# A change to a kernel

A Trainium2 kernel in Tile. Each change is traced through the code before it is run; then its result is given, and at the end why.

## The inputs

From the reference program:

~~~python
D_MODEL = 1024
BATCH = 1
SEQ = 1024
DEPTH = 1
DEC_BATCH = 8
DEC_SEQ = 8
PAST_LEN = 8192
PAGE_SIZE = 128
MIX_WIDTH = D_MODEL
W_A = MIX_WIDTH // 4
W_B = MIX_WIDTH // 4
W_C = MIX_WIDTH // 4
W_D = MIX_WIDTH - W_A - W_B - W_C
CONV_W = 4
RG_HEADS = 4
RG_HD = W_A // RG_HEADS
RG_C = 8.0
SSD_HEAD_DIM = 64
SSD_HEADS = W_B // SSD_HEAD_DIM
SSD_GROUPS = 2
SSD_STATE = 64
SSD_CHUNK = 64
SSD_BC = SSD_GROUPS * SSD_STATE
SSD_CONV_CH = W_B + 2 * SSD_BC
GDN_HEAD_DIM = 64
GDN_HEADS = W_C // GDN_HEAD_DIM
GDN_CHUNK = 64
GDN_CONV_CH = 3 * W_C
S5_GROUP = 16
S5_GROUPS = W_D // S5_GROUP
S5_STATE = 64
ALPHA = (2.0 * DEPTH) ** 0.25
BETA_OUT = (8.0 * DEPTH) ** -0.25
IN_SPLITS = (W_A, W_A,
             SSD_CONV_CH, SSD_HEADS, W_B,
             GDN_CONV_CH, GDN_HEADS, GDN_HEADS, W_C,
             W_D, W_D)
IN_COLS = sum(IN_SPLITS)
kernel_name = "hybrid_rglru_ssd_gdn_s5_step"
F32 = jnp.float32
_first_inputs = setup_inputs
_narrow_inputs = setup_inputs
~~~

The reference program's inputs, by name, type and shape:

~~~text
x_prompt: float32 [1, 1024, 1024]
x_sample: float32 [8, 8, 1024]
cache_rglru_conv: float32 [1, 8, 3, 256]
state_rglru: float32 [1, 8, 256]
cache_ssd_conv: float32 [1, 8, 3, 512]
state_ssd: float32 [1, 8, 4, 64, 64]
cache_gdn_conv: float32 [1, 8, 3, 768]
state_gdn: float32 [1, 8, 4, 64, 64]
state_s5_re: float32 [1, 8, 16, 64]
state_s5_im: float32 [1, 8, 16, 64]
w_in: float32 [1, 1024, 2828]
w_out: float32 [1, 1024, 1024]
ln_g: float32 [1, 1024]
ln_b: float32 [1, 1024]
rg_conv_w: float32 [1, 4, 256]
rg_conv_b: float32 [1, 256]
rg_gate_a_w: float32 [1, 4, 64, 64]
rg_gate_a_b: float32 [1, 256]
rg_gate_x_w: float32 [1, 4, 64, 64]
rg_gate_x_b: float32 [1, 256]
rg_lambda: float32 [1, 256]
ssd_conv_w: float32 [1, 4, 512]
ssd_conv_b: float32 [1, 512]
ssd_dt_bias: float32 [1, 4]
ssd_a_log: float32 [1, 4]
ssd_d: float32 [1, 4]
ssd_norm_w: float32 [1, 256]
gdn_conv_w: float32 [1, 4, 768]
gdn_conv_b: float32 [1, 768]
gdn_dt_bias: float32 [1, 4]
gdn_a_log: float32 [1, 4]
gdn_norm_w: float32 [1, 64]
s5_lambda_re: float32 [1, 16, 64]
s5_lambda_im: float32 [1, 16, 64]
s5_log_dt: float32 [1, 16]
s5_b_re: float32 [1, 16, 64, 16]
s5_b_im: float32 [1, 16, 64, 16]
s5_c_re: float32 [1, 16, 16, 64]
s5_c_im: float32 [1, 16, 16, 64]
s5_d: float32 [1, 256]
s5_glu_w: float32 [1, 256, 256]
s5_glu_b: float32 [1, 256]
~~~

## The kernel

This version passes the check below. Parts that the changes do not touch are left out, as marked.

~~~python
import math
from contextlib import ExitStack
import concourse.bass as bass
import concourse.tile as tile
from concourse import mybir
from concourse._compat import with_exitstack
F32 = mybir.dt.float32
F32R = mybir.dt.float32r
F16 = mybir.dt.float16
BF = mybir.dt.bfloat16
I32 = mybir.dt.int32
AF = mybir.ActivationFunctionType
OP = mybir.AluOpType
# ... lines 14 to 16 left out
P = 128
NP = 1024
NS = 64
T = NP + NS
CL = NP + 88
SW = CL + 3
NB = 8
ALPHA = 2.0 ** 0.25
BLOCKS = ((0, 320), (320, 704), (704, 1088))
C_AX, C_AG, C_XBC, C_DT, C_BG, C_QKV, C_BD, C_CG, C_DU, C_DG = (
    0, 256, 512, 1024, 1028, 1284, 2052, 2060, 2316, 2572)
def seqs(ap):
    return ap.rearrange("p (b e) -> p b e", e=11)
def toks(ap):
    return ap.rearrange("p (b e) -> p b e", e=8)
@with_exitstack
def hybrid_step(ctx, tc, I, O, dbg=None):
    nc = tc.nc
    mm = nc.tensor.matmul
    tr = nc.tensor.transpose
    act = nc.scalar.activation
    V = nc.vector
    G = nc.gpsimd
    tt, ts, stt = V.tensor_tensor, V.tensor_scalar, V.scalar_tensor_tensor
    I = {k: v[0] if k not in ("x_prompt", "x_sample") else v for k, v in I.items()}
    con = ctx.enter_context(tc.tile_pool(name="con", bufs=1))
    xp = ctx.enter_context(tc.tile_pool(name="xp", bufs=1))
    wp = ctx.enter_context(tc.tile_pool(name="wp", bufs=3))
    sm = ctx.enter_context(tc.tile_pool(name="sm", bufs=8))
# ... lines 46 to 51 stand in the diff
    uid = [0]
    def nm(s):
        uid[0] += 1
        return f"{s}_{uid[0]}"
# ... lines 56 to 61 stand in the diff
        return bp.tile([P, 256], dt, name=nm(name), tag="t")
    def tmp2(name="u", dt=F32):
        return bp.tile([P, 512], dt, name=nm(name), tag="u", bufs=1)
    def small(shape, dt=F32, name="m"):
        n = 4 * math.prod(shape[1:])
        return sm.tile(shape, dt, name=nm(name), tag="m%d" % n, bufs={144: 5, 72: 1, 64: 4, 48: 2}.get(n, 8))
    def bank(name="p", tag="b"):
        return pm.tile([P, 512], F32, name=nm(name), tag=tag)
    def run(g):
        for _ in g:
            pass
    def merge(*streams):
        live = [[g, 0.0, w] for g, w in streams]
        while live:
            e = min(live, key=lambda e: e[1] / e[2])
            try:
                c = next(e[0])
                e[1] += c
                yield c
            except StopIteration:
                live.remove(e)
    def dump(name, ap):
        if dbg is not None and name in dbg:
# ... lines 85 to 87 left out
    def row(a):
        return a.rearrange("(o d) -> o d", o=1)
    xs2 = I["x_sample"].rearrange("b j d -> (b j) d")
    xp2 = I["x_prompt"][0]
    def load_x(i, x):
        n = NS if i == 0 else P
        nc.sync.dma_start(x[:n, :1024], xs2 if i == 0 else xp2[P * (i - 1):P * i])
        return x, n
    w_in = I["w_in"].rearrange("(k p) e -> p k e", p=P)
    def load_w(parts, kn=4, pool=None):
# ... lines 98 to 102 left out
        for k0 in range(0, 8, kn):
            wr = wp.tile([P, 536], F32, name=nm("wr"), tag="wr", bufs=2)
# ... lines 105 to 110 left out
                hv_, lv = (wp.tile([P, 536], F32R, name=nm(t), tag=t)[:, :kn * n].rearrange("p (k n) -> p k n", k=kn) for t in ("wh", "wl"))
# ... lines 112 to 119 left out
    G.iota(it, pattern=[[1, P]], base=0, channel_multiplier=-1)
# ... lines 121 to 123 left out
    ts(idf, it, 0, None, op0=OP.is_equal)
    xh = xp.tile([P, 8, T], F32R, name="xh", tag="xh")
    xl = xp.tile([P, 8, T], F32R, name="xl", tag="xl")
    for i in range(9):
        x, n = load_x(i, strip(cs, name="x"))
        c0 = 0 if i == 0 else NS + P * (i - 1)
        for q in range(2):
            px = bank("px")
            pv = px.rearrange("p (k t) -> p k t", k=4)
            for k in range(4):
                kk = 4 * q + k
# ... lines 135 to 141 stand in the diff
    idb = const([P, P], BF, "idb")
    V.tensor_copy(idb, idf)
# ... lines 144 to 157 stand in the diff
    ts(negp, tri, -1.0, 1e30, op0=OP.add, op1=OP.mult)
    ts(negs, tris[:NS, :NS], -1.0, 1e30, op0=OP.add, op1=OP.mult)
# ... lines 160 to 162 left out
    for l in range(6):
# ... lines 164 to 166 left out
        nb = P // (2 * m)
        G.affine_select(v, v, pattern=[[-2 * m, nb], [0, m]], compare_op=OP.is_ge, fill=0.0, base=-m, channel_multiplier=1)
        G.affine_select(v, v, pattern=[[2 * m, nb], [0, m]], compare_op=OP.is_ge, fill=0.0, base=2 * m - 1, channel_multiplier=-1)
# ... lines 170 to 179 left out
    mexp = const([P, 4], F32, "mexp")
# ... lines 181 to 185 left out
    at = [0]
# ... lines 187 to 190 left out
    for key, k in (("gdn_conv_w", 6), ("ssd_conv_w", 4)):
        add_rows(key, I[key].rearrange("j (t c) -> (j t) c", c=P), 4 * k)
    for key, k in (("gdn_conv_b", 6), ("ssd_conv_b", 4), ("rg_gate_a_b", 2), ("rg_gate_x_b", 2), ("s5_glu_b", 2)):
        add_rows(key, I[key].rearrange("(t c) -> t c", c=P), k)
    rows["gdn_norm_w"] = at[0]
    for hh in range(2):
# ... lines 197 to 200 left out
    for key in ("rg_conv_b", "rg_lambda", "ssd_norm_w"):
# ... lines 202 to 208 left out
    def col(key, i):
        return pcol[:, rows[key] + i:rows[key] + i + 1]
    hv = const([P, 20], F32, "hv")
    for i, key in enumerate(("ssd_dt_bias", "gdn_dt_bias", "ssd_a_log", "gdn_a_log", "ssd_d")):
        G.dma_start(hv[:, 4 * i:4 * i + 4], row(I[key]).to_broadcast([P, 4]))
    nega = const([P, 8], F32, "nega")
# ... lines 215 to 232 left out
        ps = pg.tile([P, 512], F32, name=nm("pg"), tag="g")
# ... lines 234 to 239 left out
    def gemm_ch(c0, evac):
        w = load_w([(c0, c0 + P)])
        for a, b in BLOCKS:
            gemm_block(w, a, b, evac)
            yield 3.7
    flip = [0]
    def copy_out(dst, src):
        flip[0] ^= 1
        if flip[0]:
            act(dst, src, AF.Copy)
        else:
            V.tensor_copy(dst, src)
# ... lines 252 to 255 left out
        def evac(a, b, o):
            if a == 0:
                copy_out(seqs(s[:, 1027:SW])[:, :, 3:11], toks(o[:, :NS]))
                copy_out(s[:, 3:3 + b - NS], o[:, NS:])
            else:
                copy_out(s[:, 3 + a - NS:3 + b - NS], o)
# ... lines 262 to 278 left out
    def new_tails():
        return tmp("tails")[:, :162].rearrange("p (t e) -> p t e", e=27)
    def store_tails(gt, nt, oi):
        t = 0
        while t < nt:
            n = min(4, nt - t)
            pt = bank("pt")
            for j in range(n):
                tr(pt[:27, j * P:(j + 1) * P], gt[:, t + j], idf)
            o = tmp2("tl")
            copy_out(o[:27, :n * P], pt[:27, :n * P])
            nc.sync.dma_start(O[oi][0, 0, :, t * P:(t + n) * P], o[0:3, :n * P])
            nc.sync.dma_start(O[oi + 8][0].rearrange("b r c -> (b r) c")[:, t * P:(t + n) * P], o[3:27, :n * P])
            t += n
# ... lines 293 to 298 left out
        act(u, ab, AF.Exp, scale=-1.0)
        ts(nx, x, 0.0, None, op0=OP.max)
        ts(ab, u, 2.0, None, op0=OP.add)
# ... lines 302 to 313 left out
        xc = small([P, n], name="xc")
# ... lines 315 to 342 left out
    raw = const([P, 9, 12], F32, "raw")
# ... lines 344 to 348 left out
            ps = pg.tile([P, 512], F32, name=nm("pg"), tag="g")
# ... lines 350 to 360 left out
    def decays(x, bias, na):
        xb = small([P, 9, 4], name="xb")
        tt(xb, x, bias.rearrange("p (o h) -> p o h", o=1).to_broadcast([P, 9, 4]), OP.add)
        d = softplus(xb.rearrange("p a b -> p (a b)"), 36)
        dt = const([P, 9, 4], F32, "dt")
        V.tensor_copy(dt.rearrange("p a b -> p (a b)"), d)
        da = small([P, 9, 4], name="da")
        tt(da, dt, na.rearrange("p (o h) -> p o h", o=1).to_broadcast([P, 9, 4]), OP.mult)
        daf = da.rearrange("p a b -> p (a b)")
        ps = bank("ac")
        mm(ps[:, 4:36], tri, daf[:, 4:36], start=True, stop=True)
        mm(ps[:, 0:4], tris, daf[:, 0:4], start=True, stop=True)
        mm(ps[:, 44:76], ones, daf[:, 4:36], start=True, stop=True)
        mm(ps[:, 40:44], seqm, daf[:, 0:4], start=True, stop=True)
        ac = const([P, 9, 4], F32, "ac")
        acf = ac.rearrange("p a b -> p (a b)")
        V.tensor_copy(acf, ps[:, 0:36])
        nac = const([P, 9, 4], F32, "nac")
        nacf = nac.rearrange("p a b -> p (a b)")
        ts(nacf, acf, -1.0, None, op0=OP.mult)
        ea = const([P, 9, 4], F32, "ea")
        act(ea, ac, AF.Exp)
        el = const([P, 9, 4], F32, "el")
        act(el.rearrange("p a b -> p (a b)"), ps[:, 40:76], AF.Exp)
        ed = const([P, 9, 4], F32, "ed")
        tt(ed.rearrange("p a b -> p (a b)"), ps[:, 40:76], nacf, OP.add)
        act(ed, ed, AF.Exp)
        return dt, ac, nac, ea, el, ed
    def chunk_cols(ti):
        return (0, NS) if ti == 0 else (NS + P * (ti - 1), P)
# ... lines 391 to 394 left out
    def s5(dp):
        def dk(name):
            return dp.tile([P, 512], F32, name=nm(name), tag="k", bufs=4)
        def dt_(name):
            return dp.tile([P, 512], F32, name=nm(name), tag="w", bufs=4)
# ... lines 400 to 410 left out
        for j, key in enumerate(("s5_lambda_re", "s5_lambda_im")):
            a = tmp("s5r")
            nc.scalar.dma_start(a[:8, :P], I[key].rearrange("(q g) n -> q (g n)", g=2))
            tr(pk[:, 8 * j:8 * j + 8], a[:8, :P], idf[:8, :8])
        a = tmp("s5r")
# ... lines 416 to 422 stand in the diff
        pwr = bk[:, 256:384].rearrange("p (r q s) -> p r q s", r=2, q=8)
        pwa = bk[:, 384:512].rearrange("p (r q s) -> p r q s", r=2, q=8)
        bl = dk("bl")
        br = [bl[:, j * P:(j + 1) * P].rearrange("p (q j) -> p q j", j=16) for j in range(2)]
        for j, key in enumerate(("s5_b_re", "s5_b_im")):
            nc.scalar.dma_start(br[j], I[key].rearrange("(q g) n j -> (g n) q j", g=2))
        lr, li = lam[:, 0:8], lam[:, 8:16]
        dt = small([P, 8], name="dt")
        exp_fine(dt, lam[:, 16:24], 8)
        lrd = small([P, 8], name="lrd")
# ... lines 433 to 441 stand in the diff
        k = small([P, 8], name="k")
        ts(k, ang, 1.0 / (2 * math.pi), magic, op0=OP.mult, op1=OP.add)
        ts(k, k, -magic, None, op0=OP.add)
# ... lines 445 to 450 left out
        stt(rr, k, -c3, rr, OP.mult, OP.add)
        lim = 3.1415925
        rc = small([P, 8], name="rc")
        ts(rc, rr, math.pi / 2, None, op0=OP.add)
        ts(k, rc, math.pi, -2 * math.pi, op0=OP.is_gt, op1=OP.mult)
# ... lines 456 to 465 stand in the diff
        tt(pw[:, 1, 1], un[:, 1], mag, OP.mult)
        def pr2(t, a, b):
            return t[:, 0, a:b], t[:, 1, a:b]
        am = small([P, 8], name="am")
        ts(am, pw[:, 0, 1], -1.0, None, op0=OP.add)
# ... lines 471 to 490 left out
        for r_ in range(2):
            for s in range(8):
                G.tensor_copy(pwr[:, r_, :, s], pw[:, r_, 7 - s])
            V.tensor_copy(pwa[:, r_].rearrange("p q s -> p s q"), pw[:, r_, 1:9])
        u2 = small([P, 2, 8], name="u2")
# ... lines 496 to 502 stand in the diff
        nr = small([P, 8], name="nr")
        tt(nr, sq[:, 0], sq[:, 1], OP.add)
        ts(nr, nr, -0.5, 1.5, op0=OP.mult, op1=OP.add)
        for j in range(2):
            tt(u8[:, j], u8[:, j], nr, OP.mult)
# ... lines 508 to 510 left out
        for j, key in enumerate(("s5_c_re", "s5_c_im")):
# ... lines 512 to 517 left out
        drow = tmp("drow")
        nc.scalar.dma_start(drow, row(I["s5_d"]).to_broadcast([P, 256]))
        kk = dk("kk")
        kst, dm = kk[:, :256], kk[:, 256:]
        G.affine_select(dm.rearrange("p (g i) -> p g i", i=16), drow.rearrange("p (g i) -> p g i", i=16), pattern=[[0, 16], [1, 16]],
# ... lines 523 to 536 stand in the diff
            q0 = 4 * hf
            ab = strip(dp, name="ab")[:, :1024].rearrange("p (r q s j) -> p r q s j", r=2, q=4, s=8)
            pe = [pwr[:, r_, q0:q0 + 4].unsqueeze(3).to_broadcast([P, 4, 8, 16]) for r_ in range(2)]
            be = [bb[:, r_, q0:q0 + 4].unsqueeze(2).to_broadcast([P, 4, 8, 16]) for r_ in range(2)]
# ... lines 541 to 548 left out
            for g in range(2):
                sl = slice(g * 64, (g + 1) * 64)
# ... lines 551 to 556 left out
        def lags(hf):
            tz = strip(dp, name="tz")[:, :1024].rearrange("p (g t i) -> p g t i", g=8, t=8)
            for tp in range(2):
                pt = bank("tz")
# ... lines 561 to 659 left out
        pt = bank("sf")
# ... lines 661 to 679 left out
    def gammas(wk, ti, ac, nac, heads, ptag, stag, bufs):
        n = NS if ti == 0 else P
        pr_ = bank("gam", ptag)
        pv = pr_[:n, :4 * n].rearrange("p (h t) -> p h t", h=4)
        neg = negs if ti == 0 else negp
        mm(pv, idb[:n, :n], neg.unsqueeze(1).to_broadcast([n, 4, n]), start=True, stop=False)
        for j, h in enumerate(heads):
            mm(pv[:, j], ac[:n, ti, h:h + 1].to_broadcast([n, n]), idf[:n, :n], start=False, stop=(j == 3), is_transpose=True)
        g = wk.tile([P, 4, P], F32, name=nm("gam"), tag=stag, bufs=bufs)
        for j, h in enumerate(heads):
            act(g[:n, j, :n], pv[:, j], AF.Exp, bias=nac[:n, ti, h:h + 1])
        return g
    def h4(z):
        return z.rearrange("p (h d) -> p h d", h=4)
    HO = (0, 2, 1, 3)
    def gdn(wk, up, q, k, v):
        def r1(name, tag="r", bufs=4):
# ... lines 697 to 703 stand in the diff
        nea = const([P, 9, 4], F32, "nea")
        ts(nea, ea, -1.0, None, op0=OP.mult)
        def norms(tiles):
            ps = bank("ssq")
            pv = ps[:, :36].rearrange("p (c h) -> p c h", h=4)
            for hp, s in enumerate(tiles):
                z = strip(cc, name="sq")
                act(z[:, :T], s[:, :T], AF.Square)
                for ti in range(9):
                    c0, n = chunk_cols(ti)
# ... lines 714 to 725 left out
        ts(rq8, rq, 0.125, None, op0=OP.mult)
        S = const([P, 2, P], F32, "S")
        V.memset(S, 0.0)
        def prep(ti):
            c0, n = chunk_cols(ti)
# ... lines 731 to 741 left out
            kd = r1("kd", "vk", 4)
            G.tensor_tensor(h4(kd[:n]), h4(kh[:n]), bc(ed[:n, ti], 64), OP.mult)
            pT = bank("khT", "i")
            for hp in range(2):
                tr(pT[:, hp * n:(hp + 1) * n], kh[:n, hp * P:(hp + 1) * P], idf[:n, :n])
# ... lines 747 to 755 stand in the diff
                for hp in range(2):
                    for hh in range(2):
                        sl = slice(hh * 64, hh * 64 + 64)
                        mm(pb[hh][:, y, hp], k[hp][sl, c], rhs[hp][sl, c], start=True, stop=True)
            yield 1.7
            for hh in range(2):
                for hp in range(2):
                    h = 2 * hp + hh
                    stt(A[:n, 2 * hh + hp, :n], pb[hh][:, 0, hp], beta[:n, ti, h:h + 1], gam[:n, 2 * hh + hp, :n], OP.mult, OP.mult)
                tt(Pm[:n, 2 * hh:2 * hh + 2, :n], pb[hh][:, 1], gam[:n, 2 * hh:2 * hh + 2, :n], OP.mult)
            G.affine_select(A[:n, :, :n], A[:n, :, :n], pattern=[[0, 4], [1, n]], compare_op=OP.not_equal, fill=1.0, base=0, channel_multiplier=-1)
            yield 0.1
            return dict(ti=ti, n=n, c=c, vt=vt, kd=kd, A=A, P=Pm)
# ... lines 769 to 776 stand in the diff
                for b in range(nb):
                    yield slice(b * 64, b * 64 + 64)
# ... lines 779 to 783 left out
            for l in range(3 if n == NS else 6):
                pt = pk(bank("T", "i")[:, :256])
# ... lines 786 to 790 left out
                if l == 0:
                    mm(px[:n].rearrange("p (a t) -> p a t", t=64), idh[:n, :n], idq.to_broadcast([n, 8, 64]), start=True, stop=False, skip_group_check=True)
                pX, pY = pk(px[:, :256]), pk(px[:, 256:])
                for h in range(4):
                    for s in blocks():
                        mm(pX[s, h], idp[s] if Y is None else Y[s, h], t_[s, h], start=False, stop=False, skip_group_check=True)
# ... lines 797 to 803 stand in the diff
            pe = pk(bank("E", "i")[:, :256])
            for h in range(4):
                for s in blocks():
                    mm(pe[s, h], ah[s, h, s], X[s, h], start=True, stop=False)
# ... lines 808 to 838 left out
        def state(d):
# ... lines 840 to 843 left out
            if not first:
                if ti == 0:
                    KS = [h4(bank("ks")[:n, :256]) for _ in range(2)]
                    ks = lambda h: KS[h % 2][:, h // 2]
                    qs = lambda h: KS[h % 2][:, 2 + h // 2]
                    S0s = strip(up, name="S0")[:, :1024].rearrange("p (z b v) -> p z b v", z=2, b=8)
# ... lines 850 to 862 stand in the diff
                                sl = slice(hh * 64, hh * 64 + 64)
                                for b in range(8):
                                    mm(KS[hh][:, 2 * y + hp], msk[sl, b], S0[hp][sl, b], start=(b == 0), stop=(b == 7))
# ... lines 866 to 885 left out
            if ti == 0:
                for hp in range(2):
                    pe = bank("els")
                    e = r1("elx")[:NS, :P]
                    V.tensor_copy(e.rearrange("p (h d) -> p h d", h=2), bc(el[:NS, 0, 2 * hp:2 * hp + 2], 64))
                    mm(pe[:, 0:8], e, sel0, start=True, stop=True)
                    els = small([P, 8], name="els")
                    V.tensor_copy(els, pe[:, 0:8])
# ... lines 894 to 900 stand in the diff
                    tt(S0[hp], S0[hp], ps.rearrange("p (b v) -> p b v", b=8), OP.add)
                    nc.sync.dma_start(O[15][0].rearrange("b (z hh) k v -> z (hh k) b v", hh=2)[hp], S0[hp])
            else:
                ps = bank("dS")
                for hp in range(2):
                    mm(ps[:, hp * P:(hp + 1) * P], kd[:, hp * P:(hp + 1) * P], W[:, hp * P:(hp + 1) * P], start=True, stop=True)
                for hp in range(2):
                    for hh in range(2):
                        sl = slice(hh * 64, hh * 64 + 64)
# ... lines 910 to 927 left out
            rs = small([P, 4], name="ors")
# ... lines 929 to 932 left out
            tt(h4(on)[:n], h4(o)[:n], bc(rs[:n], 64), OP.mult)
            pt = bank("oT")
# ... lines 935 to 949 stand in the diff
            else:
                yield from merge((state(ds[ti]), 3.5), (make(nx), 9.0))
        po = tmp("Sout")[:, :P].rearrange("p (z v) -> p z v", z=2)
        for hh in range(2):
            sl = slice(hh * 64, hh * 64 + 64)
            V.tensor_copy(po[sl], S[sl, :, sl])
        nc.sync.dma_start(O[7][0, 0].rearrange("(z hh) k v -> (hh k) z v", hh=2), po)
    def ssd(wk, up, x, BT, CT):
        def r1(name):
# ... lines 959 to 968 stand in the diff
        V.tensor_copy(elh[64:], el[64:, :, 2:4])
        Hs = const([P, 2, 64], F32, "Hs")
        V.memset(Hs, 0.0)
        def chunk(ti):
            c0, n = chunk_cols(ti)
# ... lines 974 to 987 left out
            gam = gammas(wk, ti, ac, nac, (0, 1, 2, 3), "b", "b2", 2)
            yield 0.6
            pcb = [bank("cb0"), bank("cb1")]
            for g in range(2):
                sl = slice(g * 64, g * 64 + 64)
                mm(pcb[g][:n, :n], BT[sl, c], CT[sl, c], start=True, stop=True)
            M = g2("M")
# ... lines 995 to 1019 stand in the diff
            if ti == 0:
                sample_state(bt, xw, st)
            else:
                pst = bank("st")
                for g in range(2):
                    sl = slice(g * 64, g * 64 + 64)
# ... lines 1026 to 1033 left out
            rs = small([P, 1], name="yrs")
# ... lines 1035 to 1037 left out
            pt = bank("yT")
            for j in range(2):
                tr(pt[:, j * n:(j + 1) * n], y[:n, j * P:(j + 1) * P], idf[:n, :n])
            for j in range(2):
# ... lines 1042 to 1059 stand in the diff
                    G.memset(bcm[b2 * 64:(b2 + 1) * 64, bp_, 8 * (2 * bp_ + b2):8 * (2 * bp_ + b2) + 8], 1.0)
            pc = bank("ctr")
            for g in range(2):
                mm(pc[:, g * NS:(g + 1) * NS], selg[:, g], CT[:, c], start=True, stop=True)
# ... lines 1064 to 1067 left out
            for g in range(2):
                for bp_ in range(4):
                    mm(py[:NS, g * P:(g + 1) * P], cm[:, g, bp_], h0[:, g, bp_], start=(bp_ == 0), stop=(bp_ == 3))
# ... lines 1071 to 1077 stand in the diff
                els = small([P, 8], name="els")
                V.tensor_copy(els, pe[:, 0:8])
                bm = g2("bm").rearrange("p h t -> p (h t)").rearrange("p (b n) -> p b n", b=8)
                tt(bm[:NS], bt[:NS, g * 64:g * 64 + 64].unsqueeze(1).to_broadcast([NS, 8, 64]), bc(selq, 64), OP.mult)
                ps = bank("hs")
                mm(ps, xw[:NS, g * P:(g + 1) * P], bm[:NS].rearrange("p b n -> p (b n)"), start=True, stop=True)
# ... lines 1084 to 1090 stand in the diff
        o = tmp("ho")
        V.tensor_copy(o[:, :P], pt[:, :P])
        for g in range(2):
            nc.sync.dma_start(O[5][0, 0].rearrange("(g hh) p n -> g (hh p) n", hh=2)[g], o[:, g * 64:(g + 1) * 64])
    def rglru(wk, up, xc):
        gw = wk.tile([P, 4, P], F32, name=nm("gw"), tag="b2", bufs=2).rearrange("p (j i) m -> p j i m", j=2)
        G.memset(gw, 0.0)
        for j, key in enumerate(("rg_gate_a_w", "rg_gate_x_w")):
            for i in range(2):
                for hh in range(2):
                    sl = slice(hh * 64, hh * 64 + 64)
# ... lines 1102 to 1108 left out
        hf = small([P, 2, 9], name="hfin")
# ... lines 1110 to 1135 left out
        pt = bank("hf")
        for i in range(2):
            tr(pt[:9, i * P:(i + 1) * P], hf[:, i], idf)
        o = tmp("hfo")
        V.tensor_copy(o[:9], pt[:9, :256])
# ... lines 1141 to 1148 stand in the diff
        keep_tail(s, tails[:, i])
        if silu:
            silu_compact(s, acc)
        return s if silu else acc
    tails = new_tails()
    z = {}
    def in_c():
        for i in (2, 3, 0, 1, 4, 5):
            z[i] = yield from conv_in(C_QKV, "cache_gdn_conv", "gdn_conv_w", "gdn_conv_b", i, 6, cs, tails)
# ... lines 1158 to 1265 stand in the diff
        'ssd_dt_bias', 'ssd_a_log', 'ssd_d', 'ssd_norm_w', 'gdn_conv_w', 'gdn_conv_b', 'gdn_dt_bias', 'gdn_a_log',
        'gdn_norm_w', 's5_lambda_re', 's5_lambda_im', 's5_log_dt', 's5_b_re', 's5_b_im', 's5_c_re', 's5_c_im',
# ... lines 1268 to 1271 left out
def kernel(**inputs):
# ... lines 1273 to 1281 left out
    for i, shape in enumerate(_OUTS):
        outs.append(nc.dram_tensor(f"out_{i}_dram", shape, F32, kind="ExternalOutput").ap())
# ... lines 1284 to 1287 left out
~~~

## The check

Each version is built for the chip and then run in the instruction-level simulator with its race detector on. The run must end, and the outputs must be finite and agree with the reference within bounds. A version can fail by a data race, a semaphore race, a deadlock, NaN or inf, wrong values, a read of memory that it has not written, or a refusal by the build. The simulator fills memory that was never written with NaN and refuses most reads of bytes that still belong to an earlier tile. Tile gives a tile its slot at its first write; tiles of one tag take their slots in the order in which the code first writes them, while other ready work may be reordered; a deadlock over slots is found when the kernel is built. The race detector takes semaphore waits and drains, with what follows from them, as order. Queue order serves between TensorE's matmuls and transposes, except in the row-tile case below; on another engine it does not order a compute instruction's write after an earlier compute instruction's read, whatever the distance. It also counts as data races, when nothing orders them, two engines on one PSUM bank and 32-partition quadrant, reads included; two matmuls from different row tiles of one tiling mode into one bank and quadrant; and two Pool instructions in which different Q7 cores both read or both write the same 16 partitions, the cores being counted from each operand's start partition. A wait on an engine's compute instruction covers its earlier compute instructions. Most reads of SBUF or PSUM bytes last written under another tensor's name are refused, padding included.

## Change 1, to the kernel above

~~~diff
--- before.py
+++ after.py
@@ -46,6 +46,8 @@
     bp = ctx.enter_context(tc.tile_pool(name="bp", bufs=2))
     cs = ctx.enter_context(tc.tile_pool(name="cs", bufs=6))
     cc = ctx.enter_context(tc.tile_pool(name="cc", bufs=2))
+    dp_ = tc.tile_pool(name="dp", bufs=11, reuse_waits="tile")
+    dp = dp_.__enter__()
     pg = ctx.enter_context(tc.tile_pool(name="pg", bufs=2, space=PS))
     pm = ctx.enter_context(tc.tile_pool(name="pm", bufs=3, space=PS))
     dr = ctx.enter_context(tc.tile_pool(name="dr", bufs=1, space=DR))
@@ -56,6 +58,9 @@
     def const(shape, dt=F32, name="c"):
         n = nm(name)
         return con.tile(shape, dt, name=n, tag=n)
+    def early(shape, dt=F32, name="c"):
+        n = nm(name)
+        return dp.tile(shape, dt, name=n, tag=n, bufs=1)
     def strip(pool, dt=F32, name="s"):
         return pool.tile([P, SW], dt, name=nm(name), tag="s")
     def tmp(name="t", dt=F32):
@@ -135,7 +140,7 @@
                 tr(pv[:, k, :n], x[:n, kk * P:(kk + 1) * P], idf[:n, :n])
             act(xh[:, 4 * q:4 * q + 4, c0:c0 + n], pv[:, :, :n], AF.Copy)
             tt(xl[:, 4 * q:4 * q + 4, c0:c0 + n], pv[:, :, :n], xh[:, 4 * q:4 * q + 4, c0:c0 + n].bitcast(F32), OP.subtract)
-    tri = const([P, P], F32, "tri")
+    tri = early([P, P], F32, "tri")
     ts(tri, it, 0, None, op0=OP.is_ge)
     idh = const([P, P], F16, "idh")
     V.tensor_copy(idh, idf)
@@ -144,14 +149,14 @@
     idp = const([P, 64], F16, "idp")
     for b in range(2):
         V.tensor_copy(idp[b * 64:(b + 1) * 64], idf[b * 64:(b + 1) * 64, b * 64:(b + 1) * 64])
-    ones = const([P, P], F32, "ones")
+    ones = early([P, P], F32, "ones")
     V.memset(ones, 1.0)
-    seqm = const([P, P], F32, "seqm")
+    seqm = early([P, P], F32, "seqm")
     sv = seqm.rearrange("p (b j) -> p b j", j=8)
     ov = ones.rearrange("p (b j) -> p b j", j=8)
     G.affine_select(sv, ov, pattern=[[-8, 16], [0, 8]], compare_op=OP.is_ge, fill=0.0, base=0, channel_multiplier=1)
     G.affine_select(sv, sv, pattern=[[8, 16], [0, 8]], compare_op=OP.is_ge, fill=0.0, base=7, channel_multiplier=-1)
-    tris = const([P, P], F32, "tris")
+    tris = early([P, P], F32, "tris")
     tt(tris, tri, seqm, OP.mult)
     negp = const([P, P], BF, "negp")
     negs = const([NS, NS], BF, "negs")
@@ -416,7 +421,7 @@
         nc.scalar.dma_start(a[:8, P:P + 2], I["s5_log_dt"].rearrange("(q g) -> q g", g=2))
         V.tensor_copy(a[:8, :P].rearrange("p (g n) -> p g n", g=2), bc(a[:8, P:P + 2], 64))
         tr(pk[:, 16:24], a[:8, :P], idf[:8, :8])
-        lam = const([P, 24], F32, "lam")
+        lam = early([P, 24], F32, "lam")
         V.tensor_copy(lam, pk[:, :24])
         bk = dk("bk")
         bb = bk[:, 0:256].rearrange("p (r q j) -> p r q j", r=2, q=8)
@@ -433,9 +438,9 @@
         tt(lrd, lr, dt, OP.mult)
         ang = small([P, 8], name="ang")
         tt(ang, li, dt, OP.mult)
-        mag = const([P, 8], F32, "mag")
+        mag = early([P, 8], F32, "mag")
         exp_fine(mag, lrd, 8)
-        mag8 = const([P, 8], F32, "mag8")
+        mag8 = early([P, 8], F32, "mag8")
         tt(mag8, mag, mag, OP.mult)
         tt(mag8, mag8, mag8, OP.mult)
         tt(mag8, mag8, mag8, OP.mult)
@@ -456,10 +461,10 @@
         tt(rc, rc, k, OP.add)
         ts(rc, rc, lim, -lim, op0=OP.min, op1=OP.max)
         ts(rr, rr, lim, -lim, op0=OP.min, op1=OP.max)
-        un = const([P, 2, 8], F32, "un")
+        un = early([P, 2, 8], F32, "un")
         act(un[:, 0], rc, AF.Sin)
         act(un[:, 1], rr, AF.Sin)
-        pw = const([P, 2, 9, 8], F32, "pw")
+        pw = early([P, 2, 9, 8], F32, "pw")
         V.memset(pw[:, 0, 0], 1.0)
         V.memset(pw[:, 1, 0], 0.0)
         tt(pw[:, 0, 1], un[:, 0], mag, OP.mult)
@@ -496,7 +501,7 @@
         cmul((u2[:, 0], u2[:, 1]), (un[:, 0], un[:, 1]), (un[:, 0], un[:, 1]), [8])
         u4 = small([P, 2, 8], name="u4")
         cmul((u4[:, 0], u4[:, 1]), (u2[:, 0], u2[:, 1]), (u2[:, 0], u2[:, 1]), [8])
-        u8 = const([P, 2, 8], F32, "u8")
+        u8 = early([P, 2, 8], F32, "u8")
         cmul((u8[:, 0], u8[:, 1]), (u4[:, 0], u4[:, 1]), (u4[:, 0], u4[:, 1]), [8])
         sq = small([P, 2, 8], name="sq")
         tt(sq, u8, u8, OP.mult)
@@ -523,14 +528,14 @@
                         compare_op=OP.is_equal, fill=0.0, base=112, channel_multiplier=-1)
         kv = kst.rearrange("p (q g i) -> p q g i", q=8, g=2)
         dv = dm.rearrange("p (q g i) -> p q g i", q=8, g=2)
-        hin = const([P, 2, 64], F32, "hin")
+        hin = early([P, 2, 64], F32, "hin")
         ph = bank("hin")
         for j, key in enumerate(("state_s5_re", "state_s5_im")):
             a = tmp("h0")
             nc.scalar.dma_start(a[:64, :P], I[key].rearrange("b (q g) n -> (b q) (g n)", g=2))
             tr(ph[:, j * 64:(j + 1) * 64], a[:64, :P], idf[:64, :64])
         V.tensor_copy(hin, ph[:, :P].rearrange("p (a b) -> p a b", a=2))
-        sf = const([P, 2, 72], F32, "sf")
+        sf = early([P, 2, 72], F32, "sf")
         pk0, pk1 = bank("k0"), bank("k1")
         pkk = [z[:, :P].rearrange("p (q i) -> p q i", i=16) for z in (pk0, pk1)]
         def sums(hf):
@@ -697,7 +702,7 @@
             return wk.tile([P, 256], F32, name=nm(name), tag=tag, bufs=bufs)
         def f16(name, tag, n, bufs):
             return wk.tile([P, n], F16, name=nm(name), tag=tag, bufs=bufs)
-        dt, ac, nac, ea, el, ed = decays(raw[:, :, 8:12], hv[:, 4:8], nega[:, 4:8])
+        dt, ac, nac, ea, el, ed = dec_c
         beta = const([P, 9, 4], F32, "beta")
         act(beta, raw[:, :, 4:8], AF.Tanh, scale=0.5)
         ts(beta, beta, 0.5, 0.5, op0=OP.mult, op1=OP.add)
@@ -747,9 +752,9 @@
             for hp in range(2):
                 copy_out(k[hp][:, c], pT[:, hp * n:(hp + 1) * n])
             yield 0.2
-            gam = gammas(wk, ti, ac, nac, HO, "i", "g", 3)
+            gam = gammas(wk, ti, ac, nac, HO, "i", "g", 2)
             yield 0.6
-            A = wk.tile([P, 4, P], F32, name=nm("A"), tag="g", bufs=3)
+            A = wk.tile([P, 4, P], F32, name=nm("A"), tag="g", bufs=2)
             Pm = wk.tile([P, 4, P], F32, name=nm("Pm"), tag="py", bufs=4)
             pb = [bank("kq", "i")[:n, :4 * n].rearrange("p (y z t) -> p y z t", y=2, z=2) for _ in range(2)]
             for y, rhs in enumerate((k, q)):
@@ -769,8 +774,8 @@
         def invert(d):
             n, A = d["n"], d["A"]
             nb = n // 64
-            ah = f16("ah", "ah", 512, 2).rearrange("p (h t) -> p h t", h=4)
-            al = f16("al", "ah2", 512, 2).rearrange("p (h t) -> p h t", h=4)
+            ah = f16("ah", "ah", 512, 1).rearrange("p (h t) -> p h t", h=4)
+            al = f16("al", "ah2", 512, 1).rearrange("p (h t) -> p h t", h=4)
             V.tensor_copy(ah[:n, :, :n], A[:n, :, :n])
             G.tensor_tensor(al[:n, :, :n], A[:n, :, :n], ah[:n, :, :n], OP.subtract)
             def blocks():
@@ -797,7 +802,7 @@
                 for h in range(4):
                     for s in blocks():
                         mm(pY[s, h], t_[s, h], idp[s] if Y is None else Y[s, h], start=False, stop=h == 3, skip_group_check=True)
-                XY = f16("XY", "XY", 512, 3)
+                XY = f16("XY", "XY", 512, 2)
                 act(XY[:n], px[:n], AF.Copy)
                 X, Y = pk(XY[:, :256]), pk(XY[:, 256:])
                 yield 0.7
@@ -850,13 +855,13 @@
                     S0 = [S0s[:, z] for z in range(2)]
                     for hp in range(2):
                         nc.sync.dma_start(S0[hp], I["state_gdn"].rearrange("b (z hh) k v -> z (hh k) b v", hh=2)[hp])
-                    sqm = wk.tile([P, 4, P], F32, name=nm("sqm"), tag="g", bufs=3).rearrange("p h t -> p (h t)").rearrange("p (b e j) -> p b e j", b=8, e=8)
+                    sqm = wk.tile([P, 4, P], F32, name=nm("sqm"), tag="g", bufs=2).rearrange("p h t -> p (h t)").rearrange("p (b e j) -> p b e j", b=8, e=8)
                     G.memset(sqm, 0.0)
                     for b in range(8):
                         G.memset(sqm[:, b, b], 1.0)
                     for hp in range(2):
                         for y, src in enumerate((k, q)):
-                            msk = wk.tile([P, 4, P], F32, name=nm("mk"), tag="g", bufs=3).rearrange("p h t -> p (h t)").rearrange("p (b t) -> p b t", b=8)
+                            msk = wk.tile([P, 4, P], F32, name=nm("mk"), tag="g", bufs=2).rearrange("p h t -> p (h t)").rearrange("p (b t) -> p b t", b=8)
                             tt(msk.rearrange("p b (e j) -> p b e j", j=8), src[hp][:, c].rearrange("p (e j) -> p e j", j=8).unsqueeze(1).to_broadcast([P, 8, 8, 8]),
                                sqm, OP.mult)
                             for hh in range(2):
@@ -894,7 +899,7 @@
                     ps = bank("dS")
                     for hh in range(2):
                         h = 2 * hp + hh
-                        wm = wk.tile([P, 4, P], F32, name=nm("wm"), tag="g", bufs=3).rearrange("p h t -> p (h t)").rearrange("p (b v) -> p b v", b=8)
+                        wm = wk.tile([P, 4, P], F32, name=nm("wm"), tag="g", bufs=2).rearrange("p h t -> p (h t)").rearrange("p (b v) -> p b v", b=8)
                         tt(wm[:NS], h4(W)[:NS, h].unsqueeze(1).to_broadcast([NS, 8, 64]), bc(selq, 64), OP.mult)
                         mm(ps[hh * 64:hh * 64 + 64], kd[:NS, h * 64:(h + 1) * 64], wm[:NS].rearrange("p b v -> p (b v)"), start=True, stop=True)
                     G.tensor_tensor(S0[hp], S0[hp], bc(els, 64), OP.mult)
@@ -935,15 +940,16 @@
             for hp in range(2):
                 tr(pt[:, hp * n:(hp + 1) * n], on[:n, hp * P:(hp + 1) * P], idf[:n, :n])
             for hp in range(2):
-                copy_out(v[hp][:, c], pt[:, hp * n:(hp + 1) * n])
+                act(v[hp][:, c], pt[:, hp * n:(hp + 1) * n], AF.Copy, scale=col("gdn_norm_w", 0))
+            done.add(ti)
             yield 0.2
         yield 1.0
         ds = {}
         def make(ti):
             ds[ti] = yield from prep(ti)
             yield from invert(ds[ti])
-        seq = (1, 2, 3, 4, 5, 6, 7, 8, 0)
-        yield from make(1)
+        seq = tuple(range(9))
+        yield from make(0)
         for ti, nx in zip(seq, seq[1:] + (None,)):
             if nx is None:
                 yield from state(ds[ti])
@@ -959,10 +965,10 @@
             return wk.tile([P, 256], F32, name=nm(name), tag="b1", bufs=5)
         def g2(name):
             return wk.tile([P, 4, P], F32, name=nm(name), tag="b2", bufs=2)
-        dt, ac, nac, ea, el, ed = decays(raw[:, :, 0:4], hv[:, 0:4], nega[:, 0:4])
+        dt, ac, nac, ea, el, ed = dec_b
         wd = const([P, 9, 4], F32, "wd")
         tt(wd, ed, dt, OP.mult)
-        drow = const([P, 4, 64], F32, "drow")
+        drow = wk.tile([P, 4, 64], F32, name="drowb", tag="drow")
         V.tensor_copy(drow, bc(hv[:, 16:20], 64))
         elh = const([P, 9, 2], F32, "elh")
         V.tensor_copy(elh[:64], el[:64, :, 0:2])
@@ -995,25 +1001,26 @@
             for h in range(4):
                 stt(M[:n, h, :n], gam[:n, h, :n], dt[:n, ti, h:h + 1], pcb[h // 2][:n, :n], OP.mult, OP.mult)
             yield 0.5
+            if ti == 0:
+                st = strip(up, name="st0")[:, :1024].rearrange("p (g b n) -> p g b n", g=2, b=8)
+                for g in range(2):
+                    nc.sync.dma_start(st[:, g], I["state_ssd"].rearrange("b (g hh) p n -> g (hh p) b n", hh=2)[g])
             py = bank("yd")
             for h in range(4):
                 mm(py[:n, h * 64:(h + 1) * 64], M[:n, h, :n], h4(xt)[:n, h], start=True, stop=True)
             y = r1("y")
             G.tensor_tensor(h4(y)[:n], h4(xt)[:n], drow[:n], OP.mult)
             tt(y[:n], py[:n, :256], y[:n], OP.add)
-            if ti == 0:
-                st = strip(up, name="st0")[:, :1024].rearrange("p (g b n) -> p g b n", g=2, b=8)
-                for g in range(2):
-                    nc.sync.dma_start(st[:, g], I["state_ssd"].rearrange("b (g hh) p n -> g (hh p) b n", hh=2)[g])
             if ti != 1:
                 if ti == 0:
                     yo = sample_off(c, st)
                     yof = lambda h: yo[:n, h * 64:(h + 1) * 64]
                 else:
+                    pyo = [bank("yo0"), bank("yo1")]
                     for g in range(2):
                         sl = slice(g * 64, g * 64 + 64)
-                        mm(pcb[g][:, 128:256], CT[sl, c], Hs[sl].rearrange("p h d -> p (h d)"), start=True, stop=True)
-                    yof = lambda h: pcb[h // 2][:, 128 + 64 * (h % 2):192 + 64 * (h % 2)]
+                        mm(pyo[g][:, :P], CT[sl, c], Hs[sl].rearrange("p h d -> p (h d)"), start=True, stop=True)
+                    yof = lambda h: pyo[h // 2][:, 64 * (h % 2):64 + 64 * (h % 2)]
                 for h in range(4):
                     stt(h4(y)[:n, h], yof(h), ea[:n, ti, h:h + 1], h4(y)[:n, h], OP.mult, OP.add)
             yield 1.2
@@ -1042,18 +1049,18 @@
                 act(x[j][:, c], pt[:, j * n:(j + 1) * n], AF.Copy, scale=col("ssd_norm_w", j))
             yield 0.2
         def sample_off(c, st):
-            h0 = strip(up, name="h0T")[:, :1024].rearrange("p (g z m) -> p g z m", g=2, z=4)
+            h0 = strip(cc, name="h0T")[:, :1024].rearrange("p (g z m) -> p g z m", g=2, z=4)
             for g in range(2):
                 ph = bank("h0T")
                 for bp_ in range(4):
                     tr(ph[:, bp_ * P:(bp_ + 1) * P], st[:, g, 2 * bp_:2 * bp_ + 2].rearrange("p b n -> p (b n)"), idf)
                 copy_out(h0[:, g].rearrange("p z m -> p (z m)"), ph)
-            selg = r1("selg").rearrange("p (g m) -> p g m", g=2)
+            selg = tmp("selg").rearrange("p (g m) -> p g m", g=2)
             G.memset(selg, 0.0)
             for g in range(2):
                 for b2 in range(2):
                     V.tensor_copy(selg[g * 64:(g + 1) * 64, g, b2 * 64:(b2 + 1) * 64], idf[g * 64:(g + 1) * 64, g * 64:(g + 1) * 64])
-            bcm = r1("bcm").rearrange("p (z t) -> p z t", z=4)
+            bcm = tmp("bcm").rearrange("p (z t) -> p z t", z=4)
             G.memset(bcm, 0.0)
             for b2 in range(2):
                 for bp_ in range(4):
@@ -1071,7 +1078,7 @@
             return py
         def sample_state(bt, xw, st):
             for g in range(2):
-                e = r1("elx")[:NS, :P]
+                e = tmp("elx")[:NS, :P]
                 V.tensor_copy(e.rearrange("p (h d) -> p h d", h=2), bc(el[:NS, 0, 2 * g:2 * g + 2], 64))
                 pe = bank("els")
                 mm(pe[:, 0:8], e, sel0, start=True, stop=True)
@@ -1084,7 +1091,7 @@
                 G.tensor_tensor(st[:, g], st[:, g], bc(els, 64), OP.mult)
                 tt(st[:, g], st[:, g], ps.rearrange("p (b n) -> p b n", b=8), OP.add)
                 nc.sync.dma_start(O[13][0].rearrange("b (g hh) p n -> g (hh p) b n", hh=2)[g], st[:, g])
-        for ti in (1, 2, 3, 4, 5, 6, 7, 8, 0):
+        for ti in range(9):
             yield from chunk(ti)
         pt = bank("hT")
         tr(pt[:, :P], Hs.rearrange("p h d -> p (h d)"), idf)
@@ -1141,8 +1148,10 @@
         nc.sync.dma_start(O[3][0], o[0:1])
         nc.sync.dma_start(O[11][0], o[1:9])
         return out
-    with tc.tile_pool(name="dp", bufs=11, reuse_waits="tile") as dp:
-        s5(dp)
+    s5(dp)
+    dec_c = decays(raw[:, :, 8:12], hv[:, 4:8], nega[:, 4:8])
+    dec_b = decays(raw[:, :, 0:4], hv[:, 0:4], nega[:, 0:4])
+    dp_.__exit__(None, None, None)
     def conv_in(c0, key, wkey, bkey, i, nt, pool, tails, silu=True):
         s = yield from gemm_strip(c0, key, i, pool)
         acc = conv(s, wkey, bkey, i, nt)
@@ -1158,108 +1167,107 @@
         store_tails(tails, 6, 6)
     run(in_c())
     q, k, v = (z[0], z[1]), (z[2], z[3]), (z[4], z[5])
-    up = ctx.enter_context(tc.tile_pool(name="up", bufs=6, reuse_waits="tile"))
-    wk_ = tc.tile_pool(name="wk", bufs=1, reuse_waits="tile")
-    wk = wk_.__enter__()
-    zb, xc, hA = [], [], []
+    up = ctx.enter_context(tc.tile_pool(name="up", bufs=8, reuse_waits="tile"))
+    wk = ctx.enter_context(tc.tile_pool(name="wk", bufs=1, reuse_waits="tile"))
+    done = set()
+    mix = [None] * 8
+    def gate(c0, pool):
+        g = strip(pool, name="gate")
+        def evac(a, b, o):
+            act(g[:, a:b], o, AF.Tanh, scale=0.5)
+            stt(g[:, a:b], g[:, a:b], 1.0, o, OP.add, OP.mult)
+        yield from gemm_ch(c0, evac)
+        return g
     def side():
+        bw_ = tc.tile_pool(name="bw", bufs=1, reuse_waits="tile")
+        bw = bw_.__enter__()
+        tails, xc, zb = new_tails(), [], []
+        for i in range(2):
+            xc.append((yield from conv_in(C_AX, "cache_rglru_conv", "rg_conv_w", "rg_conv_b", i, 2, up, tails, silu=False)))
+        store_tails(tails, 2, 2)
+        hA = yield from rglru(bw, up, xc)
+        for i in range(2):
+            g = yield from gate(C_AG + P * i, up)
+            stt(toks(g[:, :NS]), toks(g[:, :NS]), 0.5, seqs(hA[i][:, NP:CL])[:, :, 3:11], OP.mult, OP.mult)
+            stt(g[:, NS:T], g[:, NS:T], 0.5, hA[i][:, :NP], OP.mult, OP.mult)
+            mix[i] = g
         tails = new_tails()
         for i in range(4):
             zb.append((yield from conv_in(C_XBC, "cache_ssd_conv", "ssd_conv_w", "ssd_conv_b", i, 4, up, tails)))
         store_tails(tails, 4, 4)
-        tails = new_tails()
+        yield from merge((ssd(bw, up, zb[0:2], zb[2], zb[3]), 30.0), (gates_cd(), 44.0))
+        mix[2:4] = zb[0:2]
+        bw_.__exit__(None, None, None)
+        yield from project()
+    gc = [None] * 2
+    def gates_cd():
         for i in range(2):
-            xc.append((yield from conv_in(C_AX, "cache_rglru_conv", "rg_conv_w", "rg_conv_b", i, 2, up, tails, silu=False)))
-        store_tails(tails, 2, 2)
-    def mixers():
-        yield from ssd(wk, up, zb[0:2], zb[2], zb[3])
-        hA.extend((yield from rglru(wk, up, xc)))
-    run(merge((gdn(wk, up, q, k, v), 100.0), (side(), 66.0)))
-    def split(m, pools_):
-        h_ = strip(pools_[0], F32R, name="mh")[:, :T]
-        l_ = strip(pools_[1], F32R, name="ml")[:, :T]
-        act(h_, m[:, :T], AF.Copy)
-        tt(l_, m[:, :T], h_.bitcast(F32), OP.subtract)
-        return h_, l_
-    def gate(c0, fin_):
-        g = strip(up, name="gate")
-        def evac(a, b, o):
-            act(g[:, a:b], o, AF.Tanh, scale=0.5)
-            stt(g[:, a:b], g[:, a:b], 1.0, o, OP.add, OP.mult)
-        yield from gemm_ch(c0, evac)
-        fin_(g)
-        return g
-    mix = [None] * 8
-    def fin_d(i):
-        def f(g):
-            y = strip(up, name="yD")
+            g = yield from gate(C_DG + P * i, up)
+            y = strip(cc, name="yD")
             nc.sync.dma_start(y[:, :T], zd_d[i])
             gv = g[:, :T].rearrange("p (c t) -> p c t", t=8)
             stt(gv, gv, 0.25, y[:, :T].rearrange("p (t c) -> p c t", t=8), OP.mult, OP.mult)
-        return f
-    def fin_a(i):
-        def f(g):
-            stt(toks(g[:, :NS]), toks(g[:, :NS]), 0.5, seqs(hA[i][:, NP:CL])[:, :, 3:11], OP.mult, OP.mult)
-            stt(g[:, NS:T], g[:, NS:T], 0.5, hA[i][:, :NP], OP.mult, OP.mult)
-        return f
-    def gates_cd():
+            mix[6 + i] = g
         for i in range(2):
-            g = yield from gate(C_CG + P * i, lambda g: stt(g[:, :T], v[i][:, :T], col("gdn_norm_w", 0), g[:, :T], OP.mult, OP.mult))
-            mix[4 + i] = split(g, (cs, cs))
-        for i in range(2):
-            g = yield from gate(C_DG + P * i, fin_d(i))
-            mix[6 + i] = split(g, ((cs, cs), (cc, cc))[i])
-    run(merge((mixers(), 40.0), (gates_cd(), 44.0)))
-    wk_.__exit__(None, None, None)
-    fin = ctx.enter_context(tc.tile_pool(name="fin", bufs=8, reuse_waits="tile"))
-    for i in range(2):
-        mix[2 + i] = split(zb[i], (fin, fin))
-    def gates_a():
-        for i in range(2):
-            g = yield from gate(C_AG + P * i, fin_a(i))
-            mix[i] = split(g, (fin, fin))
-    run(gates_a())
-    woh = xp.tile([P, 8, 1024], F32R, name="woh", tag="xh")
-    wol = xp.tile([P, 8, 1024], F32R, name="wol", tag="xl")
-    w_out = I["w_out"].rearrange("(k p) e -> p k e", p=P)
-    for k_ in range(8):
-        wr = strip(up, name="wo")[:, :1024]
-        nc.sync.dma_start(wr, w_out[:, k_])
-        act(woh[:, k_], wr, AF.Copy)
-        tt(wol[:, k_], wr, woh[:, k_].bitcast(F32), OP.subtract)
-    lnp = []
-    for key in ("ln_g", "ln_b"):
-        t = strip(up, name="ln")[:, :1024]
-        nc.sync.dma_start(t, row(I[key]).to_broadcast([P, 1024]))
-        lnp.append(t)
-    for i in range(9):
-        n = NS if i == 0 else P
-        c0 = 0 if i == 0 else NS + P * (i - 1)
-        x, _ = load_x(i, strip(up, name="x"))
-        y = strip(up, name="y")
-        st = small([P, 2, 6], name="bn")
-        for hf in range(2):
-            ps = pg.tile([P, 512], F32, name=nm("pg"), tag="g")
-            e = slice(hf * 512, hf * 512 + 512)
-            c = slice(c0, c0 + P)
-            for k_ in range(8):
-                mm(ps, mix[k_][0][:, c], woh[:, k_, e], start=(k_ == 0), stop=False)
-                mm(ps, mix[k_][0][:, c], wol[:, k_, e], start=False, stop=False)
-                mm(ps, mix[k_][1][:, c], woh[:, k_, e], start=False, stop=(k_ == 7))
-            stt(y[:n, e], x[:n, e], ALPHA, ps[:n], OP.mult, OP.add)
-            V.bn_stats(st[:n, hf], y[:n, e])
-        mv = small([P, 2], name="mv")
-        V.bn_aggr(mv[:n], st[:n])
-        v1 = small([P, 1], name="v1")
-        ts(v1[:n], mv[:n, 1:2], 1e-5, None, op0=OP.add)
-        rs = small([P, 1], name="rs")
-        G.tensor_tensor(rs[:n], v1[:n], mexp[:n, 0:1], OP.pow)
-        nb = small([P, 1], name="nb")
-        stt(nb[:n], mv[:n, 0:1], -1.0, rs[:n], OP.mult, OP.mult)
-        act(y[:n, :1024], y[:n, :1024], AF.Identity, bias=nb[:n], scale=rs[:n])
-        G.tensor_tensor(y[:n, :1024], y[:n, :1024], lnp[0][:n], OP.mult)
-        G.tensor_tensor(y[:n, :1024], y[:n, :1024], lnp[1][:n], OP.add)
-        nc.sync.dma_start(O[1].rearrange("b j d -> (b j) d") if i == 0 else O[0][0, P * (i - 1):P * i], y[:n, :1024])
+            gc[i] = yield from gate(C_CG + P * i, cc)
+    def project():
+        xq = ctx.enter_context(tc.tile_pool(name="xq", bufs=2, reuse_waits="tile"))
+        woh = xp.tile([P, 8, 1024], F32R, name="woh", tag="xh")
+        wol = xp.tile([P, 8, 1024], F32R, name="wol", tag="xl")
+        w_out = I["w_out"].rearrange("(k p) e -> p k e", p=P)
+        for k_ in range(8):
+            for e in (slice(0, 512), slice(512, 1024)):
+                wr = wp.tile([P, 536], F32, name=nm("wo"), tag="wr", bufs=2)[:, :512]
+                nc.sync.dma_start(wr, w_out[:, k_, e])
+                act(woh[:, k_, e], wr, AF.Copy)
+                tt(wol[:, k_, e], wr, woh[:, k_, e].bitcast(F32), OP.subtract)
+        lnp = []
+        for key in ("ln_g", "ln_b"):
+            t = strip(up, name="ln")[:, :1024]
+            nc.sync.dma_start(t, row(I[key]).to_broadcast([P, 1024]))
+            lnp.append(t)
+        for i in range(9):
+            c0, n = chunk_cols(i)
+            c = slice(c0, c0 + n)
+            y = xq.tile([P, 1024], F32, name=nm("y"), tag="y")
+            load_x(i, y)
+            while i not in done:
+                yield 0.5
+            for j in range(2):
+                stt(v[j][:, c], v[j][:, c], 1.0, gc[j][:, c], OP.mult, OP.mult)
+            mh, ml = [], []
+            for k0 in (0, 4):
+                h_, l_ = (wp.tile([P, 536], F32R, name=nm(t), tag=t)[:, :4 * n].rearrange("p (k n) -> p k n", k=4) for t in ("wh", "wl"))
+                for k_ in range(4):
+                    m = (v[k0 + k_ - 4] if k0 + k_ in (4, 5) else mix[k0 + k_])[:, c]
+                    act(h_[:, k_], m, AF.Copy)
+                    tt(l_[:, k_], m, h_[:, k_].bitcast(F32), OP.subtract)
+                    mh.append(h_[:, k_])
+                    ml.append(l_[:, k_])
+            st = small([P, 2, 6], name="bn")
+            for hf in range(2):
+                ps = pg.tile([P, 512], F32, name=nm("pg"), tag="g")
+                e = slice(hf * 512, hf * 512 + 512)
+                for k_ in range(8):
+                    mm(ps[:n], mh[k_], woh[:, k_, e], start=(k_ == 0), stop=False)
+                    mm(ps[:n], mh[k_], wol[:, k_, e], start=False, stop=False)
+                    mm(ps[:n], ml[k_], woh[:, k_, e], start=False, stop=(k_ == 7))
+                stt(y[:n, e], y[:n, e], ALPHA, ps[:n], OP.mult, OP.add)
+                V.bn_stats(st[:n, hf], y[:n, e])
+                yield 5.2
+            mv = small([P, 2], name="mv")
+            V.bn_aggr(mv[:n], st[:n])
+            v1 = small([P, 1], name="v1")
+            ts(v1[:n], mv[:n, 1:2], 1e-5, None, op0=OP.add)
+            rs = small([P, 1], name="rs")
+            G.tensor_tensor(rs[:n], v1[:n], mexp[:n, 0:1], OP.pow)
+            nb = small([P, 1], name="nb")
+            stt(nb[:n], mv[:n, 0:1], -1.0, rs[:n], OP.mult, OP.mult)
+            act(y[:n], y[:n], AF.Identity, bias=nb[:n], scale=rs[:n])
+            G.tensor_tensor(y[:n], y[:n], lnp[0][:n], OP.mult)
+            G.tensor_tensor(y[:n], y[:n], lnp[1][:n], OP.add)
+            nc.sync.dma_start(O[1].rearrange("b j d -> (b j) d") if i == 0 else O[0][0, P * (i - 1):P * i], y[:n])
+    run(merge((gdn(wk, up, q, k, v), 110.0), (side(), 280.0)))
 _INS = ['x_prompt', 'x_sample', 'cache_rglru_conv', 'state_rglru', 'cache_ssd_conv', 'state_ssd', 'cache_gdn_conv',
         'state_gdn', 'state_s5_re', 'state_s5_im', 'w_in', 'w_out', 'ln_g', 'ln_b', 'rg_conv_w', 'rg_conv_b',
         'rg_gate_a_w', 'rg_gate_a_b', 'rg_gate_x_w', 'rg_gate_x_b', 'rg_lambda', 'ssd_conv_w', 'ssd_conv_b',
~~~

### Trace

1. Hunks in order.
- `dp` (11 bufs) opens before `pg`/`pm`/`dr`. `early` puts one-slot tags in it: `tri`, `ones`, `seqm`, `tris`, `lam`, `mag`, `mag8`, `un`, `pw`, `u8`, `hin`, `sf`.
- gdn: `decays` is hoisted to `dec_c`; tag `g` goes 3→2, `ah`/`ah2` 2→1, `XY` 3→2. The evacuation into `v` takes scale `gdn_norm_w` and records `done`; the order becomes 0..8.
- ssd: `dec_b`; `drow` moves to the work pool, the `st` load moves earlier, `yo0`/`yo1` become own banks, `h0T` goes to `cc`, `selg`/`bcm`/`elx` go to `tmp`; order 0..8.
- Tail: `up` 6→8, a `bw` pool, `xq`, a streaming `project`, and one merge of gdn (110) with `side` (280).

2. Lifetime of `early` tiles. `decays` reads `tri`, `tris`, `ones`, `seqm`; both calls stand before `dp_.__exit__`. The printed uses in `negp`, `negs` and `affine_select` are also earlier. `lam`, `mag`, `un`, `pw`, `u8`, `hin`, `sf` are created inside `s5`, which has ended by then. Left-out lines of `norms` or `ssd` could read `ones`; no printed line does. `raw`, `hv`, `nega` are written above. Pool nesting: only the PSUM and DRAM pools open between enter and exit of `dp`, so `dp` is the last SBUF pool at its exit. `bw` likewise is on top when it exits, and `xq` opens after it.

3. Space. `con` loses four 512-byte tiles, about 1.9 KB of small s5 tiles and `drow` (1024), roughly 5 KB. `wk` loses one `g` (2048), `ah` and `ah2` (1024 each) and one `XY` (1024): 5120. `up` gains 2 × 4480 = 8960, and `drow` returns 1024. The net is about zero. `xq` needs 2 × 4096 = 8192, against `b1` 5 × 1024 plus `b2` 2 × 2048 = 9216 freed with `bw`. The full total cannot be formed from the printed lines.

4. Does tag `g` with two slots jam? make(0) writes gam0 and A0; gam0 ends with `Pm`, A0 within `invert`. Then state(0) is merged with make(1). Both counters are 0 and `min` takes the first, so state(0) runs first: `sqm`, then four `msk`. `sqm` holds one slot and each `msk` uses the other after its matmuls. No yield is printed among these lines (lines 840-843 are left out). Afterwards come gam1, A1 and the `wm` tiles. gam1 + `wm` is two; A1 + `wm` is two; gam1 + A1 meet only between the first `stt` into A and the last `Pm` write, a stretch without a yield. Three are never needed together, on the printed lines.

5. `XY` with two. The act that writes the next `XY` reads `px` after the matmuls that read the old one, so one is live inside the loop and a second slot can hold a final X. `ah` with one slot: invert(1) waits for the readers of invert(0)'s `ah`, none of which needs invert(1). No cycle.

6. Chunk order. Chunk 0 is the sample chunk with its own state (`S0`, `st`); the prompt recurrence is in `S` and `Hs`. ssd tests `ti != 1`, so ti=1 still starts the recurrence. gdn tests `first`, whose definition is left out; under the old order ti=0 was not first yet entered `if ti == 0` inside `if not first`, which fits a test on ti=1.

7. PSUM tag `b` (three banks) is now shared by gdn and ssd. cb0 and cb1 are written, and read by the four `stt`, before `yield 0.5`. `py` is read by the `tt` before yo0/yo1 are written, and these are read in the same step. If gdn holds both KS banks, one slot remains: cb0's readers h=0,1 do not need cb1, so cb1 can follow in that slot; yo0/yo1 the same. Do different row tiles meet in one bank? `pyo[g]` uses rows 0-63 and 64-127 in separate banks. By the Trainium skill's PSUM page different row tiles cannot access the same PSUM bank at the same time, which the separate banks rule out for this pair. Closed.

8. `up` with eight slots. In the ssd phase mix0, mix1 and zb0-3 are six; st0 and the first D gate make eight. The second D gate must wait for st0. st0 ends with `sample_state`, which needs `b` banks, `tmp`, `b2` and no `pg`; nothing in that chain waits on the D gate. In `project` mix0, mix1, zb0, zb1 and two D gates are six, and `lnp` brings eight exactly. `S0` of gdn comes early and is still held while rglru is in work; rglru's left-out strips fitted beside others in six before.

9. `cc` with two slots. `gc[0]` and `gc[1]` are kept until `project`. If `h0T` were first written after both, ssd would wait for ever. The two D gates cost 6 × 3.7 = 22.2, and 22.2/44 = 0.50, by which time ssd has advanced about 15 units. `sample_off` comes after printed yields of 0.6 and 0.5 in the first chunk, so `h0T` comes first. `sq` of `norms` is written before `yield 1.0`, before `side` starts.

10. `tmp` (two slots): `selg` and `bcm` are live together, one step, and the last `tails` was stored before ssd. Both are fully memset before partial writes or reads. `elx` is single.

11. `project`. `done.add(ti)` follows the act into `v`, and `while i not in done: yield 0.5` raises side's share, so gdn is advanced and the reads of `v` are emitted after the writes. `wh`/`wl` have 4·128 = 512 ≤ 536 columns, two of three slots per trip. `mm(ps[:n], ...)` has n output partitions; the PSUM tile is 512 fp32, one bank. `woh` reuses `xh` after every gate gemm. `load_x` fills `y[:n]`, and ALPHA times y plus ps is the old sum.

12. Values. Gate C was v·norm·g; now norm is in the act scale and g in the `stt`. Gate A keeps 0.5, D keeps 0.25, and zb enters with no further gate, as before. The ScalarE page of the Trainium skill gives func(scale·in + bias), and a per-partition scale pointer is legal.

13. Weighing. No printed line yields a fault. The riskiest access is the two-slot `g` tag in state(0) beside make(1), closed by `sqm` and every `msk` being written in one step before gam1. What remains is unseen: a late reader of `ones`, the space total, and yields in left-out lines. The forecast is a pass.

Verdict before the run: it passes the check (chance of passing: 70 in 100).

### Result

The version passed the check.

## Why change 1 passed

A near version deadlocked:

~~~text
DeadlockException: Deadlock detected!
Tile h0T_777_4661 (needed by I-4667, InstActivation from kernel.py::254) is waiting for a slot of tag 's' of pool 'up' (bufs=8); all of that tag's slots are held by gate_561_3123, gate_597_3374, gate_753_4525, st0_774_4650, z_629_3597, z_656_3801, z_687_4072, z_714_4245.
Tile elx_799_4806 (needed by I-4807, InstTensorCopy from kernel.py::1082) is waiting for a slot of tag 'b1' of pool 'bw' (bufs=5); all of that tag's slots are held by bg_752_4523, bt_750_4519, elx_794_4793, xw_751_4521, y_776_4658.
[cut]
~~~

From that version to this one:

~~~diff
--- before.py
+++ after.py
@@ -1050,5 +1050,5 @@
             yield 0.2
         def sample_off(c, st):
-            h0 = strip(up, name="h0T")[:, :1024].rearrange("p (g z m) -> p g z m", g=2, z=4)
+            h0 = strip(cc, name="h0T")[:, :1024].rearrange("p (g z m) -> p g z m", g=2, z=4)
             for g in range(2):
                 ph = bank("h0T")
@@ -1056,10 +1056,10 @@
                     tr(ph[:, bp_ * P:(bp_ + 1) * P], st[:, g, 2 * bp_:2 * bp_ + 2].rearrange("p b n -> p (b n)"), idf)
                 copy_out(h0[:, g].rearrange("p z m -> p (z m)"), ph)
-            selg = r1("selg").rearrange("p (g m) -> p g m", g=2)
+            selg = tmp("selg").rearrange("p (g m) -> p g m", g=2)
             G.memset(selg, 0.0)
             for g in range(2):
                 for b2 in range(2):
                     V.tensor_copy(selg[g * 64:(g + 1) * 64, g, b2 * 64:(b2 + 1) * 64], idf[g * 64:(g + 1) * 64, g * 64:(g + 1) * 64])
-            bcm = r1("bcm").rearrange("p (z t) -> p z t", z=4)
+            bcm = tmp("bcm").rearrange("p (z t) -> p z t", z=4)
             G.memset(bcm, 0.0)
             for b2 in range(2):
@@ -1079,5 +1079,5 @@
         def sample_state(bt, xw, st):
             for g in range(2):
-                e = r1("elx")[:NS, :P]
+                e = tmp("elx")[:NS, :P]
                 V.tensor_copy(e.rearrange("p (h d) -> p h d", h=2), bc(el[:NS, 0, 2 * g:2 * g + 2], 64))
                 pe = bank("els")
@@ -1204,5 +1204,5 @@
         for i in range(2):
             g = yield from gate(C_DG + P * i, up)
-            y = strip(up, name="yD")
+            y = strip(cc, name="yD")
             nc.sync.dma_start(y[:, :T], zd_d[i])
             gv = g[:, :T].rearrange("p (c t) -> p c t", t=8)
~~~

The easiest place to break is ti=0 of ssd beside `gates_cd`. Pool `up` has `bufs=8`. The near run lists its holders: two gates (likely mix[0], mix[1]), four `z` strips, `gate_753`, `st0_774`. `h0T_777` was a ninth. The mix gates, zb[0:2] and the D gate stay until `project`; `st0` needs sample work, and `z_687` and `z_714`, likely the strips passed as BT and CT, are needed by later chunks. No slot could come free, so Tile found a deadlock: its rule is that a tile gets its slot at its first write, in code order per tag.

`h0 = strip(cc, name="h0T")` removes the ninth claim, and `y = strip(cc, name="yD")` removes another. In `cc` the two lasting tiles, `gc[0]` and `gc[1]`, come after both D gates in `gates_cd`, so `h0T` is written first and released by the matmuls into `py`.

The second line concerns `b1`: `bg`, `bt`, `xw`, `y` and `elx_794` filled five slots. `y` waits for the result of `sample_off`, hence likely for `h0T`; why `elx_794` was stuck is not printed. `selg`, `bcm` and `elx` now use `tmp`, leaving `b1` to the chunk's own tiles. No run isolates one of these moves.

On a chip. No chip run of this version is shown, and a pass in the simulator leaves that open.

The trace in hindsight. The forecast was right. Steps 8 and 9 decided it: step 8's eight `up` tiles are exactly the eight holders in the message, and step 9 gives the needed order in `cc`.

Step 13's "The riskiest access is the two-slot `g` tag" is false: the near run failed over `up`, with `h0T`.

Step 8 left out that `st0` must precede the second D gate: a D gate costs 3 × 3.7 = 11.1, and 11.1/44 × 30 is about 7.6 of ssd progress, while the yields printed before `st0` sum to 1.1.

The pass settles the doubt on space. Steps 3, 4, 6 and 8 rested partly on left-out lines, step 8 for rglru's strips.

To carry over. When streams that ran one after another are merged over one bounded tag, list the tiles held to the end, add the temporaries, and check that each temporary is first written before the lasting tiles take the last slots.
